# Attention step pipeline made one stage deeper (four probability buffers, new per-unit step schedule), with the forget-gate spread table moved to its own input

A Trainium2 kernel in raw Bass, reviewed for correctness before it was run.

## The reference

~~~python
import jax, jax.numpy as jnp
from jax import lax
import numpy as np
D_MODEL = 1024
BATCH = 1
SEQ = 512
DEPTH = 2
CHUNK = 64
HEAD_DIM = 64
ROPE_THETA = 10000.0
RMS_EPS = 1e-6
A_Q_HEADS = 8
A_KV_HEADS = 2
A_WINDOW = 128
A_WINDOW_CHUNKS = A_WINDOW // CHUNK
B_HEADS = 4
B_LEFT_CHUNKS = 8
REL_CLIP = 128
C_HEADS = 4
C_BLOCK = 128
D_FF = 2816
CONV_WIDTH = 3
A_Q = A_Q_HEADS * HEAD_DIM
A_KV = A_KV_HEADS * HEAD_DIM
B_HD = B_HEADS * HEAD_DIM
C_HD = C_HEADS * HEAD_DIM
IN_SPLITS = [A_Q, A_KV, A_KV, B_HD, B_HD, B_HD, C_HD, C_HD, C_HD, C_HEADS]
N_IN = sum(IN_SPLITS)
N_BRANCH = 3
kernel_name = "hybrid_gated_swa_chunkrel_fox_convglu"
def rmsnorm(x, g):
    xf = x.astype(jnp.float32)
    y = xf * lax.rsqrt(jnp.mean(xf * xf, axis=-1, keepdims=True) + RMS_EPS)
    return (y * g.astype(jnp.float32)).astype(x.dtype)
def rope(t, pos):
    d = t.shape[-1]
    inv = ROPE_THETA ** (-jnp.arange(0, d, 2, dtype=jnp.float32) / d)
    ang = pos[:, None] * inv[None, :]
    cos, sin = jnp.cos(ang)[:, None, :], jnp.sin(ang)[:, None, :]
    tf = t.astype(jnp.float32)
    t1, t2 = tf[..., : d // 2], tf[..., d // 2:]
    return jnp.concatenate([t1 * cos - t2 * sin, t2 * cos + t1 * sin], axis=-1).astype(t.dtype)
def chunk_band(t, n_prev):
    b, s, h, d = t.shape
    nc = s // CHUNK
    tc = t.reshape(b, nc, CHUNK, h, d)
    tp = jnp.pad(tc, ((0, 0), (n_prev, 0), (0, 0), (0, 0), (0, 0)))
    return jnp.concatenate([tp[:, j:j + nc] for j in range(n_prev + 1)], axis=2)
def band_valid(nc, n_prev):
    c = jnp.arange(nc)[:, None]
    kk = jnp.arange((n_prev + 1) * CHUNK)[None, :]
    return (c - n_prev + kk // CHUNK) >= 0
def swa_sink_attention(q, k, v, sinks):
    b, s, hq, d = q.shape
    nc = s // CHUNK
    g = hq // A_KV_HEADS
    n_prev = A_WINDOW_CHUNKS - 1
    qc = q.reshape(b, nc, CHUNK, A_KV_HEADS, g, d)
    kb, vb = chunk_band(k, n_prev), chunk_band(v, n_prev)
    logits = jnp.einsum('bnqhgd,bnkhd->bnhgqk', qc, kb).astype(jnp.float32) * (d ** -0.5)
    valid = band_valid(nc, n_prev)
    logits = jnp.where(valid[None, :, None, None, None, :], logits, -jnp.inf)
    sink = jnp.broadcast_to(sinks.astype(jnp.float32).reshape(1, 1, A_KV_HEADS, g, 1, 1),
                            logits.shape[:-1] + (1,))
    probs = jax.nn.softmax(jnp.concatenate([logits, sink], axis=-1), axis=-1)[..., :-1]
    out = jnp.einsum('bnhgqk,bnkhd->bnqhgd', probs.astype(v.dtype), vb)
    return out.reshape(b, s, hq * d)
def chunk_relpos_attention(q, k, v, rel_table):
    b, s, h, d = q.shape
    nc = s // CHUNK
    n_prev = B_LEFT_CHUNKS
    kw = (n_prev + 1) * CHUNK
    qc = q.reshape(b, nc, CHUNK, h, d)
    kb, vb = chunk_band(k, n_prev), chunk_band(v, n_prev)
    logits = jnp.einsum('bnqhd,bnkhd->bnhqk', qc, kb).astype(jnp.float32) * (d ** -0.5)
    rel = jnp.arange(CHUNK)[:, None] + n_prev * CHUNK - jnp.arange(kw)[None, :]
    idx = jnp.clip(rel, -REL_CLIP, REL_CLIP) + REL_CLIP
    bias = rel_table.astype(jnp.float32)[:, idx]
    logits = logits + bias[None, None]
    valid = band_valid(nc, n_prev)
    logits = jnp.where(valid[None, :, None, None, :], logits, -jnp.inf)
    probs = jax.nn.softmax(logits, axis=-1)
    out = jnp.einsum('bnhqk,bnkhd->bnqhd', probs.astype(v.dtype), vb)
    return out.reshape(b, s, h * d)
def forgetting_attention(q, k, v, log_f):
    b, s, h, d = q.shape
    nb = s // C_BLOCK
    F = jnp.cumsum(log_f, axis=1)
    Fk = F.transpose(0, 2, 1)
    qb = q.reshape(b, nb, C_BLOCK, h, d).transpose(1, 0, 2, 3, 4)
    Fqb = F.reshape(b, nb, C_BLOCK, h).transpose(1, 0, 3, 2)
    starts = jnp.arange(nb) * C_BLOCK
    key_pos = jnp.arange(s)
    def block(args):
        q_blk, Fq, t0 = args
        logits = jnp.einsum('bqhd,bshd->bhqs', q_blk, k).astype(jnp.float32) * (d ** -0.5)
        logits = logits + Fq[..., None] - Fk[:, :, None, :]
        qpos = t0 + jnp.arange(C_BLOCK)
        logits = jnp.where(key_pos[None, :] <= qpos[:, None], logits, -jnp.inf)
        p = jax.nn.softmax(logits, axis=-1)
        return jnp.einsum('bhqs,bshd->bqhd', p.astype(v.dtype), v)
    out = lax.map(block, (qb, Fqb, starts))
    return out.transpose(1, 0, 2, 3, 4).reshape(b, s, h * d)
def hybrid_mixer(xn, w_in, b_f, sinks, rel_table, w_gate, b_gate, w_br_a, w_br_b, w_br_c, w_out):
    b, s, _ = xn.shape
    u = xn @ w_in
    offs = [int(o) for o in np.cumsum(IN_SPLITS)[:-1]]
    qa, ka, va, qb, kb, vb, qc, kc, vc, fc = jnp.split(u, offs, axis=-1)
    pos = jnp.arange(s, dtype=jnp.float32)
    hd = HEAD_DIM
    qa = rope(qa.reshape(b, s, A_Q_HEADS, hd), pos)
    ka = rope(ka.reshape(b, s, A_KV_HEADS, hd), pos)
    ya = swa_sink_attention(qa, ka, va.reshape(b, s, A_KV_HEADS, hd), sinks)
    yb = chunk_relpos_attention(qb.reshape(b, s, B_HEADS, hd), kb.reshape(b, s, B_HEADS, hd),
                                vb.reshape(b, s, B_HEADS, hd), rel_table)
    log_f = jax.nn.log_sigmoid((fc + b_f).astype(jnp.float32))
    yc = forgetting_attention(qc.reshape(b, s, C_HEADS, hd), kc.reshape(b, s, C_HEADS, hd),
                              vc.reshape(b, s, C_HEADS, hd), log_f)
    gates = jax.nn.sigmoid(xn @ w_gate + b_gate).reshape(b, s, N_BRANCH, D_MODEL)
    merged = (gates[:, :, 0] * (ya @ w_br_a) + gates[:, :, 1] * (yb @ w_br_b)
              + gates[:, :, 2] * (yc @ w_br_c))
    return merged @ w_out
def conv_glu_ffn(xn, w_up, conv_w, conv_b, w_down):
    h = xn @ w_up
    s = h.shape[1]
    hp = jnp.pad(h, ((0, 0), (CONV_WIDTH - 1, 0), (0, 0)))
    hc = conv_b
    for j in range(CONV_WIDTH):
        hc = hc + hp[:, j:j + s] * conv_w[j]
    gate, up = jnp.split(hc, 2, axis=-1)
    return (jax.nn.silu(gate) * up) @ w_down
def setup_inputs(seed: int = 0) -> dict:
    key = jax.random.key(seed)
    ks = jax.random.split(key, 20)
    f32 = jnp.float32
    def nrm(k, shape, scale):
        return jax.random.normal(k, shape, f32) * scale
    L = DEPTH
    return {
        "x": nrm(ks[0], (BATCH, SEQ, D_MODEL), 1.0),
        "norm1_g": 1.0 + nrm(ks[1], (L, D_MODEL), 0.02),
        "w_in": nrm(ks[2], (L, D_MODEL, N_IN), D_MODEL ** -0.5),
        "b_f": 3.0 + nrm(ks[3], (L, C_HEADS), 0.5),
        "sinks": nrm(ks[4], (L, A_Q_HEADS), 0.5),
        "rel_bias": nrm(ks[5], (L, B_HEADS, 2 * REL_CLIP + 1), 0.1),
        "w_gate": nrm(ks[6], (L, D_MODEL, N_BRANCH * D_MODEL), D_MODEL ** -0.5),
        "b_gate": nrm(ks[7], (L, N_BRANCH * D_MODEL), 0.02),
        "w_br_a": nrm(ks[8], (L, A_Q, D_MODEL), A_Q ** -0.5),
        "w_br_b": nrm(ks[9], (L, B_HD, D_MODEL), B_HD ** -0.5),
        "w_br_c": nrm(ks[10], (L, C_HD, D_MODEL), C_HD ** -0.5),
        "w_out": nrm(ks[11], (L, D_MODEL, D_MODEL), D_MODEL ** -0.5),
        "norm2_g": 1.0 + nrm(ks[12], (L, D_MODEL), 0.02),
        "w_up": nrm(ks[13], (L, D_MODEL, 2 * D_FF), D_MODEL ** -0.5),
        "conv_w": nrm(ks[14], (L, CONV_WIDTH, 2 * D_FF), CONV_WIDTH ** -0.5),
        "conv_b": nrm(ks[15], (L, 2 * D_FF), 0.02),
        "w_down": nrm(ks[16], (L, D_FF, D_MODEL), D_FF ** -0.5),
        "final_g": 1.0 + nrm(ks[17], (D_MODEL,), 0.02),
    }
def reference(x, norm1_g, w_in, b_f, sinks, rel_bias, w_gate, b_gate, w_br_a, w_br_b, w_br_c,
              w_out, norm2_g, w_up, conv_w, conv_b, w_down, final_g):
    h = x
    for l in range(DEPTH):
        h = h + hybrid_mixer(rmsnorm(h, norm1_g[l]), w_in[l], b_f[l], sinks[l], rel_bias[l],
                             w_gate[l], b_gate[l], w_br_a[l], w_br_b[l], w_br_c[l], w_out[l])
        h = h + conv_glu_ffn(rmsnorm(h, norm2_g[l]), w_up[l], conv_w[l], conv_b[l], w_down[l])
    return rmsnorm(h, final_g)
_drawn_inputs = setup_inputs
def setup_inputs(seed=0):
    import zlib
    import numpy as np
    out = dict(_drawn_inputs(seed))
    spreads = {}
    factors = {'norm1_g': 5.404,
     'sinks': 8.0,
     'rel_bias': 6.722,
     'b_gate': 8.0,
     'norm2_g': 2.786,
     'final_g': 2.873}
    for name, (base, spread) in spreads.items():
        noise = np.random.default_rng([zlib.crc32(name.encode()), seed]).standard_normal(out[name].shape)
        drawn = base * np.exp(spread * noise) if base else spread * noise
        out[name] = __import__('jax').numpy.asarray(drawn.astype(out[name].dtype))
    for name, factor in factors.items():
        out[name] = (out[name] * factor).astype(out[name].dtype)
    return out
~~~

## The kernel before

This version passed the check below.

Parts that the change does not touch are left out, as marked.

~~~python
from contextlib import ExitStack
import concourse.bass as bass
import numpy as np
from concourse import mybir
F32 = mybir.dt.float32
F32R = mybir.dt.float32r
ACT = mybir.ActivationFunctionType
ALU = mybir.AluOpType
P = 128
L = 2
S = 512
D = 1024
C = D // P
T = S // P
HD = 64
Q_SCALE = HD ** -0.5
EPS = 1e-6
A_PAIRS, B_PAIRS, C_PAIRS = 4, 2, 2
PAIRS = A_PAIRS + B_PAIRS + C_PAIRS
REL_CLIP = 128
EXT = P + S
D_FF = 2816
FF = D_FF // P
HALVES = (12, 10)
NEG = -1e30
LOWEST = -3e38
RAW = 4
SPL = 2
SLOT = 8 * P
WIN = [("win", i) for i in range(18)]
GATES = [u for b in range(3) for p in range(C // 2)
         for u in (("gate", b, 2 * p), ("gate", b, 2 * p + 1), ("proj", b, p))]
WOUT = [("wout", m) for m in range(C)]
MIX = WIN + GATES + WOUT
NMIX = len(MIX)
NUP = 2 * FF
NDOWN = 2 * 2 * C
UNITS = NMIX + NUP + NDOWN
PROJ_K = (A_PAIRS, B_PAIRS, C_PAIRS)
PROJ_K0 = (0, A_PAIRS, A_PAIRS + B_PAIRS)
Q_WIN = {0: 0, 1: 1, 2: 2, 3: 3, 6: 4, 7: 5, 12: 6, 13: 7}
K_WIN = {4: 0, 8: 1, 9: 2, 14: 3, 15: 4}
V_WIN = {5: 0, 10: 1, 11: 2, 16: 3, 17: 4}
ROPE = [0, 1, 2, 3, 4]
V_AT = {7: 0, 12: 1, 13: 2, 18: 3, 19: 4}
AUG_AT = 15
REL_AT = 14
F_AT = 2
STEPS = [(p, t, s) for p in range(PAIRS) for t in range(T) for s in range(2)]
NSTEP = len(STEPS)
SPLIT_QK = [[("q", p, s, s) for s in range(2)] +
            [("k", max(0, p - 3), s, to) for s in range(2) for to in (s, 1 - s) if p == 0 or p >= A_PAIRS]
            for p in range(PAIRS)]
QK_AT = [sum(len(x) for x in SPLIT_QK[:p]) for p in range(PAIRS + 1)]
QK_UNIT = 6
FIRST_B = A_PAIRS * T * 2
FIRST_C = (A_PAIRS + B_PAIRS) * T * 2
def steps_per_unit():
    n = [0] * NMIX
    left = NSTEP + 3
    for u in range(NMIX):
        if u < 7:
            want = 0
        elif u < 18:
            want = 3
        elif u < 26:
            want = 2
        else:
            want = 1
        n[u] = min(want, left)
        left -= n[u]
    assert left == 0
    first = [sum(n[:u]) for u in range(NMIX)]
    return n, first
N_STEPS, STEP0 = steps_per_unit()
# ... lines 76 to 89 left out
AHEAD, INSIDE, GMIX = groups_of_mixer()
NBANK = 4
assert GMIX % NBANK == 0 and NMIX % SPL == 0 and NUP % RAW == 0 and NDOWN % RAW == 0
def const_array():
    i, j = np.arange(P)[:, None], np.arange(2 * P)[None, :]
    chunk = S // 8
    parts = {}
    parts["ident"] = np.eye(P)
    parts["mean"] = np.full((P, P), 1.0 / D)
    age = (i // chunk + 2) - j // chunk
    parts["mask_a"] = np.where((age == 0) | (age == 1), 0.0, NEG)
    parts["mask_b"] = np.where(j[:, :P] // chunk <= i // chunk, 0.0, NEG)
    parts["mask_c"] = np.concatenate([np.zeros((P, S - P)), np.where(j[:, :P] <= i, 0.0, NEG)], 1)
    spread = np.zeros((P, 2, 2, P))
    spread1 = np.zeros((P, 2))
    for f in range(4):
        for part in range(2):
            spread[f, 0, part, 32 * f + part] = 1.0
            spread[f, 1, part, 32 * f + 2 + part] = -1.0
            spread1[32 * f + 2 + part, 0] = spread1[32 * f + part, 1] = 1.0
    parts["spread"] = spread.reshape(P, 4 * P)
    parts["spread1"] = spread1
    parts["eps"] = np.full((P, 1), EPS)
    return np.concatenate([parts[n] for n in CONST_AT], 1).astype(np.float32)
CONST_AT, CONST_COLS = {}, 0
for _name, _n in (("ident", P), ("mean", P), ("mask_a", 2 * P), ("mask_b", P), ("mask_c", S), ("spread", 4 * P),
                  ("spread1", 2), ("eps", 1)):
    CONST_AT[_name] = (CONST_COLS, _n)
    CONST_COLS += _n
def rotary_table():
    inv = np.float32(10000.0) ** (-np.arange(0, HD, 2, dtype=np.float32) / np.float32(HD))
    ang = np.arange(S, dtype=np.float32)[None, :] * inv.astype(np.float32)[:, None]
    rows = np.tile(ang, (P // (HD // 2), 1)).astype(np.float64)
    return np.stack([np.cos(rows), np.sin(rows)], 1).astype(np.float32)
def qk_items(i):
    p, j = i // (2 * T) + 1, i % (2 * T) - 1
    return SPLIT_QK[p][j:j + 1] if p < PAIRS and j >= 0 else []
def width(step):
    p, t, _ = STEPS[step]
# ... lines 129 to 135 left out
def raw_dmas(n):
    if n < NMIX:
        u = MIX[n]
        return 2 if (u[0] == "win" and 0 < u[1] < 4) or (u[0] == "proj" and u[1] == 0) else 1
    return 1
RAW_PER_LAYER = [sum(raw_dmas(n) for n in range(UNITS) if raw_slot(n) == s) for s in range(RAW)]
RAW_AT_FFN = [sum(raw_dmas(n) for n in range(NMIX) if raw_slot(n) == s) for s in range(RAW)]
# ... lines 143 to 147 left out
def build(nc, A):
    with ExitStack() as ctx:
        def sb(name, shape, dt=F32):
            return ctx.enter_context(nc.sbuf_tensor(name, shape, dt))
        def ps(name):
            return ctx.enter_context(nc.psum_tensor(name, [P, S], F32))
        def sem(name):
            return ctx.enter_context(nc.semaphore(name))
# ... lines 156 to 162 left out
        v = sb("v", [P, 5, T, P])
        raw = sb("raw", [P, RAW, SLOT])
        whi = sb("whi", [P, SPL, SLOT], F32R)
        wlo = sb("wlo", [P, SPL, SLOT], F32R)
        rt = sb("rt", [P, S])
        tab = sb("tab", [P, 2, S])
        f_rows = sb("f_rows", [P, 2, S], F32R)
        spread = sb("spread", [4, 2, 2, P], F32R)
        rel = sb("rel", [P, 4, S])
        prob = [sb(f"prob{i}", [P, S]) for i in range(3)]
        probT = [sb(f"probT{i}", [P, S]) for i in range(2)]
        tmp = [sb(f"tmp{i}", [P, S]) for i in range(2)]
        consts = sb("consts", [P, CONST_COLS])
        def const(name):
            at, n = CONST_AT[name]
            return consts[:, at:at + n]
        ident, mean = const("ident"), const("mean")
        mask_a, mask_b, mask_c = const("mask_a"), const("mask_b"), const("mask_c")
        spread1, eps = const("spread1"), const("eps")
        gains = sb("gains", [P, (2 * L + 1) * C])
        conv = sb("conv", [P, L * 2 * FF * 4])
# ... lines 184 to 189 left out
        mx = sb("mx", [P, 4])
        nmx = sb("nmx", [P, 4])
        sums = sb("sums", [P, 4])
        sink_e = sb("sink_e", [P, 4])
        rsum = sb("rsum", [P, 4])
        hi_f = hg[:, 0].bitcast(F32)
        rel_ext = nc.dram_tensor("rel_ext", [L * 4, P, EXT], F32, kind="Internal").ap()
        x_in = q[:, :, :].rearrange("p c s -> p (c s)").rearrange("p (t d) -> p t d", t=T)
        out_st = x_in
        ext = k[0:8, 0:2, :].rearrange("p c s -> p (c s)")
        relr = k[0:8, 2, 0:2 * REL_CLIP + 1]
        sq = probT
        ssum = prob[2]
        f_lin, f_aux, f_min, f_cum = prob[0], prob[1], prob[2], probT[0]
        rot, vt = tmp
        q_st = [act2[:, p] for p in range(PAIRS)]
        f_part = [act2[0:4, PAIRS - 1, i, :] for i in range(2)]
        acc = [q[:, m, :] for m in range(6)] + [k[:, 0, :], v[:, 0].rearrange("p t d -> p (t d)")]
        MERGED_AT = [0, 1, 2, 3, 4, 5, 8, 9]
        def k_st(kc, s):
            return act2[:, PAIRS + 2 * (kc % 2) + s]
        HP = S + 2
# ... lines 212 to 215 left out
        bank = [ps(f"dense{i}") for i in range(NBANK)]
        bank_s = [ps("scores0"), ps("scores1")]
        bank_t = ps("turned")
        bank_y = ps("branch")
        raw_in = [sem(f"raw_in{i}") for i in range(RAW)]
        ident_in = sem("ident_in")
        gains_in = sem("gains_in")
        const_in = sem("const_in")
        x_in_s = [sem(f"x_in{i}") for i in range(4)]
        rel_in = sem("rel_in")
# ... lines 226 to 267 left out
        half_b = signal("half_b", 1)
        rel_m = signal("rel_m", 4)
        scores = signal("scores", NSTEP, 1)
        s_max = signal("s_max", NSTEP, 2)
        s_neg = signal("s_neg", NSTEP, 1)
        s_exp = signal("s_exp", NSTEP)
        s_tot = signal("s_tot", FIRST_B)
        s_rcp = signal("s_rcp", NSTEP)
        s_norm = signal("s_norm", NSTEP)
        turned = signal("turned", NSTEP, 3)
        p_t = signal("p_t", NSTEP, 1)
        pv = signal("pv", NSTEP, 2)
        y_hi = signal("y_hi", PAIRS)
        y_lo = signal("y_lo", PAIRS, 1)
        gate_x = signal("gate_x", 3 * C)
        gate_t = signal("gate_t", 3 * C, 1)
        prod = signal("prod", 2 * C)
        summed = signal("summed", 3 * C)
        m_hi = signal("m_hi", C)
# ... lines 287 to 296 left out
        glu_lo = signal("glu_lo", FF, 2)
        spread_r = sem("spread_r")
        y_fin = sem("y_fin")
        t_fin = sem("t_fin")
# ... lines 301 to 344 left out
        def _(sp):
# ... lines 346 to 413 left out
            def load_layer_head(l):
                wait_alone(sp, "sp", scores.sem, scores.at(l, -1))
                sp.dma_start(tab[:, :, :], A["rotary"]).then_inc(tab_in, 16)
                wait_alone(sp, "sp", wf_lo_s.sem, wf_lo_s.at(l, -1))
                sp.dma_start(wf[:, :, :], one(w_in[dsl(l, 1), :, :, 18 * P:18 * P + 4])).then_inc(wf_in, 16)
# ... lines 419 to 449 left out
            sp.wait_ge(stored, 2 * T * 16)
        @block.tensor
        def _(pe):
            mm = nc.tensor.matmul
            pe.sem_inc(used.sem, used.head)
            pe.sem_inc(turned.sem, turned.head)
            pe.sem_inc(pv.sem, pv.head)
            pe.sem_inc(scores.sem, scores.head)
            pe.sem_inc(v_turn.sem, v_turn.head)
            pe.wait_ge(ident_in, 16)
            for c in range(C):
                if c % 2 == 0:
                    pe.wait_ge(x_in_s[c // 2], 16)
                if c >= 4:
                    pe.wait_ge(h_new.sem, c - 3)
                for t in range(T):
                    last = nc.tensor.transpose(bank[c % 4][:, t * P:(t + 1) * P], x_in[:, t, c * P:(c + 1) * P],
                                               ident[:, :])
                last.then_inc(x_turned, 1)
            pe.wait_ge(const_in, 32)
            def split_mm(out, col, s, xhi, xlo, start, stop, m=P):
                a, b = whi[:, s, col:col + m], wlo[:, s, col:col + m]
                mm(out, a, xhi, start=start, stop=False)
                mm(out, a, xlo, start=False, stop=False)
                return mm(out, b, xhi, start=False, stop=stop)
            def bank_free(l, g):
                if g < NBANK:
                    pe.wait_ge(h_new.sem, h_new.at(l, g - NBANK))
                else:
                    sig, e = freed[g - NBANK]
                    pe.wait_ge(sig.sem, sig.at(l, e))
            def mean_squares(l, e):
                pe.wait_ge(ssum_done.sem, ssum_done.at(l, e * C - 1))
                mm(bank_t[:, :], mean, ssum[:, :], start=True, stop=True).then_inc(ms.sem, 1)
            def step_scores(l, i):
                p, t, s = STEPS[i]
# ... lines 486 to 489 left out
                forget = p >= A_PAIRS + B_PAIRS
                if s == 0 and t == 0:
                    pe.wait_ge(qk_lo.sem, qk_lo.at(l, QK_AT[p + 1] - 1))
                    if forget:
                        pe.wait_ge(aug.sem, aug.at(l, 1))
                b = bank_s[i % 2]
                n = max(w, 2 * P)
                a, kk = q_st[p][:, s, t * P:(t + 1) * P], k_st(kc, s)
# ... lines 498 to 501 left out
                    last = mm(b[:, 0:n], f_rows[f:f + 4, 0, t * P:(t + 1) * P], f_rows[f:f + 4, 1, 0:n],
                              start=False, stop=True)
                last.then_inc(scores.sem, 1)
            def step_turn(l, i):
                pe.wait_ge(s_norm.sem, s_norm.at(l, i))
                pe.wait_ge(p_t.sem, p_t.at(l, i - 1))
                if i == 0:
                    pe.wait_ge(v_done.sem, v_done.at(l, 0))
                for j in range(width(i) // P):
                    last = nc.tensor.transpose(bank_t[:, j * P:(j + 1) * P], prob[i % 3][:, j * P:(j + 1) * P],
                                               ident[:, :])
                last.then_inc(turned.sem, 1)
            def step_pv(l, i):
                p, t, s = STEPS[i]
                pe.wait_ge(p_t.sem, p_t.at(l, i))
                if (t, s) == (0, 0):
                    pe.wait_ge(y_lo.sem, y_lo.at(l, p - 1))
                vc = 0 if p < A_PAIRS else p - 3
                if (t, s) == (0, 0):
                    pe.wait_ge(v_done.sem, v_done.at(l, vc))
                nk = width(i) // P
                for j in range(nk):
                    last = mm(bank_y[s * HD:(s + 1) * HD, t * P:(t + 1) * P],
                              v[:, vc, t + 1 - nk + j, s * HD:(s + 1) * HD],
                              probT[i % 2][:, j * P:(j + 1) * P], start=j == 0, stop=j == nk - 1)
                last.then_inc(pv.sem, 1)
            def attention_step(l, i):
                if i < NSTEP:
                    step_scores(l, i)
                if 2 <= i < NSTEP + 2:
                    step_turn(l, i - 2)
                if 3 <= i:
                    step_pv(l, i - 3)
            def turn_v(l, c, out):
                pe.wait_ge(qkv.sem, qkv.at(l, [i for i in V_WIN if V_WIN[i] == c][0]))
                for t in range(T):
                    last = nc.tensor.transpose(out[:, t * P:(t + 1) * P], vt[:, t * P:(t + 1) * P], ident[:, :])
                return last
            def ahead(l, n):
                if n == F_AT:
                    pe.wait_ge(wf_lo_s.sem, wf_lo_s.at(l, 0))
                    pe.wait_ge(rms.sem, rms.at(l, 0))
                    for c in range(C):
                        mm(bank_t[0:4, :], wf_hi[:, c, :], hg[:, 0, c, :], start=c == 0, stop=False)
                        mm(bank_t[0:4, :], wf_hi[:, c, :], hg[:, 1, c, :], start=False, stop=False)
                        last = mm(bank_t[0:4, :], wf_lo[:, c, :], hg[:, 0, c, :], start=False, stop=c == C - 1)
                    last.then_inc(f_ps.sem, 1)
                if V_AT.get(n) == 0:
                    pe.wait_ge(f_x.sem, f_x.at(l, 0))
                    turn_v(l, 0, bank_t).then_inc(v_turn.sem, 1)
                for kind, c, g in AHEAD[n]:
                    bank_free(l, g)
# ... lines 554 to 556 left out
                    else:
                        pe.wait_ge(spread_r, 1)
                        pe.wait_ge(f_lo.sem, f_lo.at(l, 0))
                        mm(bank[g % 4][:, :], spread[:, c, 0, :], f_part[0], start=True, stop=False)
                        mm(bank[g % 4][:, :], spread[:, c, 1, :], f_part[1], start=False, stop=True).then_inc(group.sem, 1)
            def mixer_tiles(u):
                if u[0] in ("win", "gate"):
# ... lines 564 to 657 left out
        def _(act):
            fn = nc.scalar.activation
            act.sem_inc(p_t.sem, p_t.head)
            act.sem_inc(gate_t.sem, gate_t.head)
            def split_hi(l, n, s, r, arrived, cols):
                act.wait_ge(raw_in[r], arrived)
                act.wait_ge(used.sem, used.at(l, n - SPL))
                fn(whi[:, s, 0:cols], raw[:, r, 0:cols], ACT.Copy).then_inc(w_hi.sem, 1)
            def split_hi_mixer(l, n):
                split_hi(l, n, n % SPL, raw_slot(n), raw_value(l, n), unit_cols(MIX[n]))
            def split_hi_ffn(l, f, r, cols):
                split_hi(l, NMIX + f, r % SPL, r, raw_value_ffn(l, f, r), cols)
            def gained_hi(m, row, ready):
                act.wait_ge(h_new.sem, ready)
                fn(hg[:, 0, m, :], h[:, m, :], ACT.Copy, scale=gain(row, m)).then_inc(hg_hi.sem, 1)
            def square(m, ready, free_sq):
                act.wait_ge(h_new.sem, ready)
                if free_sq is not None:
                    act.wait_ge(ssum_done.sem, free_sq)
                fn(sq[m % 2][:, :], h[:, m, :], ACT.Square).then_inc(sq_done.sem, 1)
            def norm_chunk(l, e, m):
                row, ready = 2 * l + 1 + e, h_new.at(l, e * C + m)
                free_sq = ssum_done.at(l, e * C + m - 2) if m >= 2 else None
                if m < C - 1:
                    gained_hi(m, row, ready)
                square(m, ready, free_sq)
                if m == C - 1:
                    gained_hi(m, row, ready)
            def root(l, e):
                act.wait_ge(ms.sem, ms.at(l, e))
                fn(rt[:, :], bank_t[:, :], ACT.Sqrt, bias=eps).then_inc(rms.sem, 1)
            act.dma_start(ident, A["consts"][:, 0:P]).then_inc(ident_in, 16)
            act.dma_start(gains[:, :], A["gains"]).then_inc(gains_in, 16)
            act.dma_start(relr, A["rel_rev"]).then_inc(rel_in, 16)
            act.dma_start(consts[:, P:], A["consts"][:, P:]).then_inc(const_in, 16)
            act.dma_start(conv[:, :], A["conv"]).then_inc(const_in, 16)
            act.wait_ge(gains_in, 16)
            for c in range(C):
                gained_hi(c, 0, c + 1)
                square(c, c + 1, c - 1 if c >= 2 else None)
                if c == 1:
                    split_hi(0, 0, 0, 0, 16, SLOT)
            act.wait_ge(const_in, 32)
            fn(spread[:, :, :, :].rearrange("p c i n -> p (c i n)"), const("spread")[0:4, :], ACT.Copy).then_inc(spread_r, 1)
            def forget_abs(l):
                act.wait_ge(small_in, 16 * l + 16)
                act.wait_ge(f_x.sem, f_x.at(l, 0))
                fn(f_aux[0:4, :], f_lin[0:4, :], ACT.Abs, bias=small[0:4, 3 * C + 8:3 * C + 9]).then_inc(f_abs.sem, 1)
            def forget_exp(l):
                act.wait_ge(f_abs.sem, f_abs.at(l, 0))
                fn(f_aux[0:4, :], f_aux[0:4, :], ACT.Exp, scale=-1.0).then_inc(f_exp.sem, 1)
            def forget_log(l):
                act.wait_ge(f_exp.sem, f_exp.at(l, 0))
                fn(f_aux[0:4, :], f_aux[0:4, :], ACT.Ln, bias=1.0).then_inc(f_log.sem, 1)
            def forget_hi(l):
                act.wait_ge(f_sum.sem, f_sum.at(l, 0))
                fn(f_part[0], f_cum[0:4, :], ACT.Copy).then_inc(f_hi.sem, 1)
            def split_qk_hi(l, item):
                kind, c, s, to = item
# ... lines 717 to 719 left out
                if kind == "q":
                    fn(q_st[c][r, s, :], q[r, c, :], ACT.Copy).then_inc(qk_hi.sem, 1)
                else:
                    fn(k_st(c, s)[to * HD:(to + 1) * HD, 0, :], k[r, c, :], ACT.Copy).then_inc(qk_hi.sem, 1)
            def step_exp(l, i):
                p, _, s = STEPS[i]
                w, r = width(i), i % 4
                act.wait_ge(s_neg.sem, s_neg.at(l, i))
                if p < A_PAIRS:
                    head = p + A_PAIRS * s
                    fn(sink_e[:, r:r + 1], small[:, 3 * C + head:3 * C + head + 1], ACT.Exp, bias=nmx[:, r:r + 1])
                fn(prob[i % 3][:, 0:w], prob[i % 3][:, 0:w], ACT.Exp, bias=nmx[:, r:r + 1],
                   accum_out=sums[:, r:r + 1]).then_inc(s_exp.sem, 1)
            def step_copy(l, i):
                w = width(i)
                act.wait_ge(turned.sem, turned.at(l, i))
                act.wait_ge(pv.sem, pv.at(l, i - 2))
                fn(probT[i % 2][:, 0:w], bank_t[:, 0:w], ACT.Copy).then_inc(p_t.sem, 1)
            def branch_hi(l, p):
                act.wait_ge(pv.sem, pv.at(l, 8 * p + 7))
                fn(act2[:, p, 0, :], bank_y[:, :], ACT.Copy).then_inc(y_hi.sem, 1)
            def attention_step(l, i):
                if 2 <= i < NSTEP + 2:
                    step_copy(l, i - 2)
                if 3 <= i and (i - 3) % 8 == 7:
                    branch_hi(l, (i - 3) // 8)
                if i < NSTEP:
                    step_exp(l, i)
                for item in qk_items(i):
                    split_qk_hi(l, item)
            def rotate(l, n):
                g = INSIDE[n][0]
                act.wait_ge(used.sem, used.at(l, n))
                if n > 0:
                    act.wait_ge(qkv.sem, qkv.at(l, n - 1))
                scale = Q_SCALE if n in Q_WIN else 1.0
                for r in range(4):
                    src, sign = (r + 1, -scale) if r % 2 == 0 else (r - 1, scale)
                    last = fn(rot[32 * r:32 * r + 32, :], bank[g % 4][32 * src:32 * src + 32, :], ACT.Copy, scale=sign)
                last.then_inc(rotated.sem, 1)
            def merged_hi(l, m):
                act.wait_ge(summed.sem, summed.at(l, 2 * C + m))
                fn(act2[:, MERGED_AT[m], 0, :], acc[m], ACT.Copy, scale=0.5).then_inc(m_hi.sem, 1)
            def after(l, n):
                u = MIX[n]
                if u[0] == "win" and u[1] in ROPE:
                    rotate(l, n)
                if u[0] == "gate":
# ... lines 768 to 771 left out
                    t = tmp[u[2] % 2]
                    fn(t[:, :], t[:, :], ACT.Tanh, scale=0.5, bias=gate_b[:, e:e + 1]).then_inc(gate_t.sem, 1)
                if u[0] == "proj" and u[1] == 2:
                    for m in (2 * u[2], 2 * u[2] + 1):
                        merged_hi(l, m)
# ... lines 777 to 779 left out
            def conv_tap2(l, i, jj, pair):
                act.wait_ge(hp.sem, hp.at(l, 2 * pair + i))
                act.wait_ge(glu_lo.sem, glu_lo.at(l, pair - 2))
                fn(cv[i][jj], hpad[i][jj][:, 2:HP], ACT.Identity, scale=cpar(l, i * FF + pair, 2),
                   bias=cpar(l, i * FF + pair, 3)).then_inc(tap2.sem, 1)
            def up_pair(l, half, j, jj, before):
                f, pair = UP0[half] + 2 * j, PAIR0[half] + j
# ... lines 787 to 795 left out
            def gated(l, half, j, jj):
                pair = PAIR0[half] + j
                conv_tap2(l, 1, jj, pair)
                act.wait_ge(tap0.sem, tap0.at(l, 2 * pair))
                fn(th[jj], cv[0][jj], ACT.Tanh, scale=0.5).then_inc(tanh.sem, 1)
                act.wait_ge(glu.sem, glu.at(l, pair))
                fn(act2[:, dsl(j, 1), 0, :].rearrange("p c s -> p (c s)"), th[jj], ACT.Copy).then_inc(glu_hi.sem, 1)
            with act.Fori(0, L) as l:
                for n in range(NMIX):
# ... lines 805 to 808 left out
                    if n == 0:
                        act.wait_ge(wf_in, 16 * l + 16)
                        fn(wf_hi[:, :, :], wf[:, :, :], ACT.Copy).then_inc(wf_hi_s.sem, 1)
                        root(l, 0)
                    if n > 0:
# ... lines 814 to 851 left out
            act.wait_ge(ms.sem, ms.at(L, 0))
            fn(stat[:, 0, :], bank_t[:, 0:T], ACT.Sqrt, bias=eps).then_inc(rms.sem, 1)
            act.wait_ge(rrms_fin, 1)
            for i in range(1, 2 * T, 2):
                act.wait_ge(t_fin, i + 1)
                fn(out_st[:, i // 2, S:2 * S], bank[i % 4][:, :], ACT.Copy, scale=stat[:, 1, i // 2:i // 2 + 1]).then_inc(o_fin_a, 1)
        @block.vector
        def _(dve):
# ... lines 860 to 907 left out
            def forget_x(l):
                dve.wait_ge(f_ps.sem, f_ps.at(l, 0))
                ve.tensor_tensor(f_lin[0:4, :], bank_t[0:4, :], rt[0:4, :], ALU.mult).then_inc(f_x.sem, 1)
            def forget_sum(l):
                dve.wait_ge(f_abs.sem, f_abs.at(l, 0))
# ... lines 913 to 919 left out
            def mask_rel(l):
                dve.wait_ge(relrow_in, 64 * l + 64)
                for i in range(4):
                    ve.tensor_tensor(rel[:, i, S - P:S], rel[:, i, S - P:S], mask_b, ALU.add).then_inc(rel_m.sem, 1)
            def forget_lo(l):
                dve.wait_ge(f_hi.sem, f_hi.at(l, 0))
# ... lines 926 to 937 left out
            def step_max(l, i):
                p, t, s = STEPS[i]
                w, r = width(i), i % 4
                if i == FIRST_B:
                    dve.wait_ge(rel_m.sem, rel_m.at(l, 3))
                if p < A_PAIRS:
                    bias = mask_a[:, 2 * P - w:2 * P]
                elif p < A_PAIRS + B_PAIRS:
                    bias = rel[:, 2 * (p - A_PAIRS) + s, S - w:S]
                else:
                    bias = mask_c[:, S - w:S]
                dve.wait_ge(scores.sem, scores.at(l, i))
                wait_alone(dve, "dve", turned.sem, turned.at(l, i - 3))
                ve.tensor_tensor_reduce(out=prob[i % 3][:, 0:w], in0=bank_s[i % 2][:, 0:w], in1=bias, scale=1.0,
                                        scalar=LOWEST, op0=ALU.add, op1=ALU.max,
                                        accum_out=mx[:, r:r + 1]).then_inc(s_max.sem, 1)
                dve.wait_ge(s_max.sem, s_max.at(l, i))
                if p < A_PAIRS:
                    head = p + A_PAIRS * s
                    if i == 0:
                        dve.wait_ge(small_in, 16 * l + 16)
                    ve.tensor_scalar(nmx[:, r:r + 1], mx[:, r:r + 1], small[:, 3 * C + head:3 * C + head + 1], -1.0,
                                     ALU.max, ALU.mult).then_inc(s_neg.sem, 1)
                else:
                    ve.tensor_scalar(nmx[:, r:r + 1], mx[:, r:r + 1], -1.0, None, ALU.mult).then_inc(s_neg.sem, 1)
            def step_norm(l, i):
                p, _, _ = STEPS[i]
                w, r = width(i), i % 4
                dve.wait_ge(s_exp.sem, s_exp.at(l, i))
                if p < A_PAIRS:
                    ve.tensor_tensor(sums[:, r:r + 1], sums[:, r:r + 1], sink_e[:, r:r + 1], ALU.add).then_inc(s_tot.sem, 1)
                    dve.wait_ge(s_tot.sem, s_tot.at(l, i))
                ve.reciprocal(rsum[:, r:r + 1], sums[:, r:r + 1]).then_inc(s_rcp.sem, 1)
                dve.wait_ge(s_rcp.sem, s_rcp.at(l, i))
                ve.tensor_scalar(prob[i % 3][:, 0:w], prob[i % 3][:, 0:w], rsum[:, r:r + 1], None,
                                 ALU.mult).then_inc(s_norm.sem, 1)
            def branch_lo(l, p):
                dve.wait_ge(y_hi.sem, y_hi.at(l, p))
                ve.tensor_tensor(act2[:, p, 1, :], bank_y[:, :], act2[:, p, 0, :].bitcast(F32),
                                 ALU.subtract).then_inc(y_lo.sem, 1)
            def attention_step(l, i):
                if i < NSTEP:
                    step_max(l, i)
                if 1 <= i < NSTEP + 1:
                    step_norm(l, i - 1)
                if 3 <= i and (i - 3) % 8 == 7:
                    branch_lo(l, (i - 3) // 8)
                for item in qk_items(i - 1):
                    p = (i - 1) // (2 * T) + 1
                    split_qk_lo(l, QK_AT[p] + SPLIT_QK[p].index(item), item)
            def ahead(l, n):
                if n == F_AT:
                    forget_x(l)
                if V_AT.get(n) == 0:
                    dve.wait_ge(v_turn.sem, v_turn.at(l, 0))
                    ve.tensor_copy(v[:, 0].rearrange("p t d -> p (t d)"), bank_t[:, :]).then_inc(v_done.sem, 1)
                for kind, c, g in AHEAD[n]:
                    if kind == "v":
                        dve.wait_ge(v_turn.sem, v_turn.at(l, c))
                        ve.tensor_copy(v[:, c].rearrange("p t d -> p (t d)"), bank[g % 4][:, :]).then_inc(v_done.sem, 1)
                    else:
                        dve.wait_ge(group.sem, group.at(l, c))
                        ve.tensor_scalar(f_rows[:, c, :], bank[g % 4][:, :], spread1[:, c:c + 1], None,
                                         ALU.add).then_inc(aug.sem, 1)
            def after(l, n):
                u, g = MIX[n], INSIDE[n][0]
                b = bank[g % 4]
                if u[0] == "wout" and u[1] > 0:
                    norm_lo(l, u[1] - 1, u[1] - 1, 2 * l + 1)
                if u[0] != "proj":
                    dve.wait_ge(used.sem, used.at(l, n))
                if u[0] == "win":
                    i = u[1]
                    if i in ROPE:
                        scale = Q_SCALE if i in Q_WIN else 1.0
                        dst = q[:, Q_WIN[i], :] if i in Q_WIN else k[:, K_WIN[i], :]
                        dve.wait_ge(rotated.sem, rotated.at(l, i))
                        ve.scalar_tensor_tensor(out=dst, in0=b[:, :], scalar=scale, in1=tab[:, 0, :],
                                                op0=ALU.mult, op1=ALU.mult).then_inc(rope_cos.sem, 1)
                        ve.tensor_tensor(rot[:, :], rot[:, :], tab[:, 1, :], ALU.mult).then_inc(rope_sin.sem, 1)
                        dve.wait_ge(rope_cos.sem, rope_cos.at(l, i))
                        dve.wait_ge(rope_sin.sem, rope_sin.at(l, i))
                        ve.tensor_tensor(dst, dst, rot[:, :], ALU.add).then_inc(qkv.sem, 1)
                    elif i in Q_WIN:
                        ve.scalar_tensor_tensor(out=q[:, Q_WIN[i], :], in0=b[:, :], scalar=Q_SCALE, in1=rt[:, :],
                                                op0=ALU.mult, op1=ALU.mult).then_inc(qkv.sem, 1)
# ... lines 1024 to 1087 left out
            def down_evac(l, half, u, m):
                if half == 1 and m > 0:
                    norm_lo(l, C + m - 1, m - 1, 2 * l + 2)
                dve.wait_ge(used.sem, used.at(l, NMIX + DOWN0[half] + u))
                ve.tensor_tensor(h[:, m, :], h[:, m, :], bank[m % NBANK][:, :],
                                 ALU.add).then_inc(h_new.sem if half else h_mid.sem, 1)
            def up_pair(l, half, j, jj, before, before2):
                f = UP0[half] + 2 * j
                if not (half == 0 and isinstance(j, int) and j == 0):
                    split_lo_ffn(l, f, 2 * jj, SLOT)
                if before2:
                    gated_lo(l, half, j - 2, jj)
                elif before and half == 0:
                    reciprocal_rms(l, 1)
                    ve.memset(pads[:, :, 0:2], 0.0).then_inc(pad0.sem, 1)
# ... lines 1103 to 1105 left out
                if before:
                    taps(l, half, 0, j - 1, 1 - jj)
                    hp_evac(l, half, 1, j - 1, 1 - jj)
                elif half == 1:
                    down_evac(l, 0, 2 * C - 1, C - 1)
                split_lo_ffn(l, f + 1, 2 * jj + 1, SLOT)
                if before:
                    gated(l, half, j - 1, 1 - jj)
                if before or half == 1:
                    hp_evac(l, half, 0, j, jj)
            def halve_gate_bias(l):
                dve.wait_ge(small_in, 16 * l + 16)
                ve.tensor_scalar(gate_b[:, :], small[:, 0:3 * C], 0.5, None, ALU.mult).then_inc(half_b.sem, 1)
            dve.wait_ge(const_in, 32)
            with dve.Fori(0, L) as l:
                for n in range(NMIX):
                    if n + 1 < NMIX:
                        split_lo_mixer(l, n + 1)
                    else:
                        split_lo_ffn(l, 0, 0, SLOT)
                    if n == 0:
                        dve.wait_ge(wf_hi_s.sem, wf_hi_s.at(l, 0))
                        ve.tensor_tensor(wf_lo[:, :, :], wf[:, :, :], wf_hi[:, :, :].bitcast(F32),
# ... lines 1129 to 1178 left out
            for c in range(C):
                dve.wait_ge(sq_done.sem, sq_done.at(L, c - C))
                ve.tensor_scalar(h[:, c, :], h[:, c, :], gain(2 * L, c), None, ALU.mult).then_inc(y_fin, 1)
            dve.wait_ge(rms.sem, rms.at(L, 0))
            ve.reciprocal(stat[:, 1, :], stat[:, 0, :]).then_inc(rrms_fin, 1)
# ... lines 1184 to 1207 left out
def kernel(**inputs):
    import concourse.bacc as bacc
    from concourse.bass_utils import run_bass_kernel_spmd
    a = {name: np.ascontiguousarray(x) for name, x in inputs.items()}
    def chunks(x):
        x = x.reshape(*x.shape[:-1], -1, P)
        return np.moveaxis(x, -1, 0)
    norms = np.stack([a["norm1_g"], a["norm2_g"]], 1).reshape(2 * L, D)
    small = np.zeros((L, P, 3 * C + 9), np.float32)
    small[:, :, 0:3 * C] = np.moveaxis(chunks(a["b_gate"]), 0, 1)
    small[:, :, 3 * C:3 * C + 8] = a["sinks"][:, None, :]
    small[:, 0:4, 3 * C + 8] = a["b_f"]
    conv = np.concatenate([a["conv_w"], a["conv_b"][:, None, :]], 1)
    conv = np.moveaxis(chunks(conv), 2, 3).reshape(P, -1)
    first = np.concatenate([a["w_in"][:, :, h * HD:(h + 1) * HD] for h in (0, A_PAIRS)], 2)
    arrays = {
        "x": a["x"], "w_in": a["w_in"], "w_first": np.concatenate([first, first[:1]], 0), "w_gate": a["w_gate"], "w_br_a": a["w_br_a"], "w_br_b": a["w_br_b"],
        "w_br_c": a["w_br_c"], "w_out": a["w_out"], "w_up": a["w_up"], "w_down": a["w_down"],
        "gains": chunks(np.concatenate([norms, a["final_g"][None]], 0)).reshape(P, -1),
        "conv": conv, "small": small,
        "rel_rev": a["rel_bias"][:, :, ::-1].reshape(L * 4, 2 * REL_CLIP + 1),
        "consts": const_array(), "rotary": rotary_table(),
    }
    nc = bacc.Bacc("TRN2", target_bir_lowering=False, num_devices=1)
    aps = {}
    for name, x in arrays.items():
        arrays[name] = np.ascontiguousarray(x)
        aps[name] = nc.dram_tensor(f"in_{name}", x.shape, F32, kind="ExternalInput").ap()
    aps["out"] = nc.dram_tensor("out_0", (1, S, D), F32, kind="ExternalOutput").ap()
    build(nc, aps)
    r = run_bass_kernel_spmd(nc, [{f"in_{n}": x for n, x in arrays.items()}], core_ids=[0])
    return r.results[0]["out_0"]
~~~

## The change

The change lets the transpose and probability-times-value stages trail the score stage by three and four steps instead of two and three. The tensor engine then no longer waits on a normalisation that has only just been issued. A fourth `prob` buffer carries the extra step in flight. Its 2 KiB per partition comes from taking the 512-column spread table out of `consts` and staging it at start-up in four rows of `v`. The number of steps per weight unit is adjusted so that attention still ends before the last branch's projections.

~~~diff
--- before.py
+++ after.py
@@ -47,8 +47,10 @@
 REL_AT = 14
 F_AT = 2
 STEPS = [(p, t, s) for p in range(PAIRS) for t in range(T) for s in range(2)]
 NSTEP = len(STEPS)
+TURN, PV = 3, 4
+NPROB = TURN + 1
 SPLIT_QK = [[("q", p, s, s) for s in range(2)] +
             [("k", max(0, p - 3), s, to) for s in range(2) for to in (s, 1 - s) if p == 0 or p >= A_PAIRS]
             for p in range(PAIRS)]
 QK_AT = [sum(len(x) for x in SPLIT_QK[:p]) for p in range(PAIRS + 1)]
@@ -56,15 +58,15 @@
 FIRST_B = A_PAIRS * T * 2
 FIRST_C = (A_PAIRS + B_PAIRS) * T * 2
 def steps_per_unit():
     n = [0] * NMIX
-    left = NSTEP + 3
+    left = NSTEP + PV
     for u in range(NMIX):
         if u < 7:
             want = 0
         elif u < 18:
             want = 3
-        elif u < 26:
+        elif u < 28:
             want = 2
         else:
             want = 1
         n[u] = min(want, left)
@@ -99,24 +101,27 @@
     age = (i // chunk + 2) - j // chunk
     parts["mask_a"] = np.where((age == 0) | (age == 1), 0.0, NEG)
     parts["mask_b"] = np.where(j[:, :P] // chunk <= i // chunk, 0.0, NEG)
     parts["mask_c"] = np.concatenate([np.zeros((P, S - P)), np.where(j[:, :P] <= i, 0.0, NEG)], 1)
-    spread = np.zeros((P, 2, 2, P))
     spread1 = np.zeros((P, 2))
+    for f in range(4):
+        for part in range(2):
+            spread1[32 * f + 2 + part, 0] = spread1[32 * f + part, 1] = 1.0
+    parts["spread1"] = spread1
+    parts["eps"] = np.full((P, 1), EPS)
+    return np.concatenate([parts[n] for n in CONST_AT], 1).astype(np.float32)
+CONST_AT, CONST_COLS = {}, 0
+for _name, _n in (("ident", P), ("mean", P), ("mask_a", 2 * P), ("mask_b", P), ("mask_c", S),
+                  ("spread1", 2), ("eps", 1)):
+    CONST_AT[_name] = (CONST_COLS, _n)
+    CONST_COLS += _n
+def spread_array():
+    spread = np.zeros((4, 2, 2, P), np.float32)
     for f in range(4):
         for part in range(2):
             spread[f, 0, part, 32 * f + part] = 1.0
             spread[f, 1, part, 32 * f + 2 + part] = -1.0
-            spread1[32 * f + 2 + part, 0] = spread1[32 * f + part, 1] = 1.0
-    parts["spread"] = spread.reshape(P, 4 * P)
-    parts["spread1"] = spread1
-    parts["eps"] = np.full((P, 1), EPS)
-    return np.concatenate([parts[n] for n in CONST_AT], 1).astype(np.float32)
-CONST_AT, CONST_COLS = {}, 0
-for _name, _n in (("ident", P), ("mean", P), ("mask_a", 2 * P), ("mask_b", P), ("mask_c", S), ("spread", 4 * P),
-                  ("spread1", 2), ("eps", 1)):
-    CONST_AT[_name] = (CONST_COLS, _n)
-    CONST_COLS += _n
+    return spread.reshape(4, 4 * P)
 def rotary_table():
     inv = np.float32(10000.0) ** (-np.arange(0, HD, 2, dtype=np.float32) / np.float32(HD))
     ang = np.arange(S, dtype=np.float32)[None, :] * inv.astype(np.float32)[:, None]
     rows = np.tile(ang, (P // (HD // 2), 1)).astype(np.float64)
@@ -168,9 +173,9 @@
         tab = sb("tab", [P, 2, S])
         f_rows = sb("f_rows", [P, 2, S], F32R)
         spread = sb("spread", [4, 2, 2, P], F32R)
         rel = sb("rel", [P, 4, S])
-        prob = [sb(f"prob{i}", [P, S]) for i in range(3)]
+        prob = [sb(f"prob{i}", [P, S]) for i in range(NPROB)]
         probT = [sb(f"probT{i}", [P, S]) for i in range(2)]
         tmp = [sb(f"tmp{i}", [P, S]) for i in range(2)]
         consts = sb("consts", [P, CONST_COLS])
         def const(name):
@@ -197,8 +202,9 @@
         x_in = q[:, :, :].rearrange("p c s -> p (c s)").rearrange("p (t d) -> p t d", t=T)
         out_st = x_in
         ext = k[0:8, 0:2, :].rearrange("p c s -> p (c s)")
         relr = k[0:8, 2, 0:2 * REL_CLIP + 1]
+        spread_in = v[0:4, 0].rearrange("p t d -> p (t d)")
         sq = probT
         ssum = prob[2]
         f_lin, f_aux, f_min, f_cum = prob[0], prob[1], prob[2], probT[0]
         rot, vt = tmp
@@ -273,9 +279,9 @@
         s_exp = signal("s_exp", NSTEP)
         s_tot = signal("s_tot", FIRST_B)
         s_rcp = signal("s_rcp", NSTEP)
         s_norm = signal("s_norm", NSTEP)
-        turned = signal("turned", NSTEP, 3)
+        turned = signal("turned", NSTEP, NPROB)
         p_t = signal("p_t", NSTEP, 1)
         pv = signal("pv", NSTEP, 2)
         y_hi = signal("y_hi", PAIRS)
         y_lo = signal("y_lo", PAIRS, 1)
@@ -465,9 +471,9 @@
                 for t in range(T):
                     last = nc.tensor.transpose(bank[c % 4][:, t * P:(t + 1) * P], x_in[:, t, c * P:(c + 1) * P],
                                                ident[:, :])
                 last.then_inc(x_turned, 1)
-            pe.wait_ge(const_in, 32)
+            pe.wait_ge(const_in, 48)
             def split_mm(out, col, s, xhi, xlo, start, stop, m=P):
                 a, b = whi[:, s, col:col + m], wlo[:, s, col:col + m]
                 mm(out, a, xhi, start=start, stop=False)
                 mm(out, a, xlo, start=False, stop=False)
@@ -507,9 +513,9 @@
                 pe.wait_ge(p_t.sem, p_t.at(l, i - 1))
                 if i == 0:
                     pe.wait_ge(v_done.sem, v_done.at(l, 0))
                 for j in range(width(i) // P):
-                    last = nc.tensor.transpose(bank_t[:, j * P:(j + 1) * P], prob[i % 3][:, j * P:(j + 1) * P],
+                    last = nc.tensor.transpose(bank_t[:, j * P:(j + 1) * P], prob[i % NPROB][:, j * P:(j + 1) * P],
                                                ident[:, :])
                 last.then_inc(turned.sem, 1)
             def step_pv(l, i):
                 p, t, s = STEPS[i]
@@ -527,12 +533,12 @@
                 last.then_inc(pv.sem, 1)
             def attention_step(l, i):
                 if i < NSTEP:
                     step_scores(l, i)
-                if 2 <= i < NSTEP + 2:
-                    step_turn(l, i - 2)
-                if 3 <= i:
-                    step_pv(l, i - 3)
+                if TURN <= i < NSTEP + TURN:
+                    step_turn(l, i - TURN)
+                if PV <= i:
+                    step_pv(l, i - PV)
             def turn_v(l, c, out):
                 pe.wait_ge(qkv.sem, qkv.at(l, [i for i in V_WIN if V_WIN[i] == c][0]))
                 for t in range(T):
                     last = nc.tensor.transpose(out[:, t * P:(t + 1) * P], vt[:, t * P:(t + 1) * P], ident[:, :])
@@ -690,16 +696,17 @@
             act.dma_start(gains[:, :], A["gains"]).then_inc(gains_in, 16)
             act.dma_start(relr, A["rel_rev"]).then_inc(rel_in, 16)
             act.dma_start(consts[:, P:], A["consts"][:, P:]).then_inc(const_in, 16)
             act.dma_start(conv[:, :], A["conv"]).then_inc(const_in, 16)
+            act.dma_start(spread_in, A["spread"]).then_inc(const_in, 16)
             act.wait_ge(gains_in, 16)
             for c in range(C):
                 gained_hi(c, 0, c + 1)
                 square(c, c + 1, c - 1 if c >= 2 else None)
                 if c == 1:
                     split_hi(0, 0, 0, 0, 16, SLOT)
-            act.wait_ge(const_in, 32)
-            fn(spread[:, :, :, :].rearrange("p c i n -> p (c i n)"), const("spread")[0:4, :], ACT.Copy).then_inc(spread_r, 1)
+            act.wait_ge(const_in, 48)
+            fn(spread[:, :, :, :].rearrange("p c i n -> p (c i n)"), spread_in, ACT.Copy).then_inc(spread_r, 1)
             def forget_abs(l):
                 act.wait_ge(small_in, 16 * l + 16)
                 act.wait_ge(f_x.sem, f_x.at(l, 0))
                 fn(f_aux[0:4, :], f_lin[0:4, :], ACT.Abs, bias=small[0:4, 3 * C + 8:3 * C + 9]).then_inc(f_abs.sem, 1)
@@ -727,9 +734,9 @@
                 act.wait_ge(s_neg.sem, s_neg.at(l, i))
                 if p < A_PAIRS:
                     head = p + A_PAIRS * s
                     fn(sink_e[:, r:r + 1], small[:, 3 * C + head:3 * C + head + 1], ACT.Exp, bias=nmx[:, r:r + 1])
-                fn(prob[i % 3][:, 0:w], prob[i % 3][:, 0:w], ACT.Exp, bias=nmx[:, r:r + 1],
+                fn(prob[i % NPROB][:, 0:w], prob[i % NPROB][:, 0:w], ACT.Exp, bias=nmx[:, r:r + 1],
                    accum_out=sums[:, r:r + 1]).then_inc(s_exp.sem, 1)
             def step_copy(l, i):
                 w = width(i)
                 act.wait_ge(turned.sem, turned.at(l, i))
@@ -738,12 +745,12 @@
             def branch_hi(l, p):
                 act.wait_ge(pv.sem, pv.at(l, 8 * p + 7))
                 fn(act2[:, p, 0, :], bank_y[:, :], ACT.Copy).then_inc(y_hi.sem, 1)
             def attention_step(l, i):
-                if 2 <= i < NSTEP + 2:
-                    step_copy(l, i - 2)
-                if 3 <= i and (i - 3) % 8 == 7:
-                    branch_hi(l, (i - 3) // 8)
+                if TURN <= i < NSTEP + TURN:
+                    step_copy(l, i - TURN)
+                if PV <= i and (i - PV) % 8 == 7:
+                    branch_hi(l, (i - PV) // 8)
                 if i < NSTEP:
                     step_exp(l, i)
                 for item in qk_items(i):
                     split_qk_hi(l, item)
@@ -946,10 +953,10 @@
                     bias = rel[:, 2 * (p - A_PAIRS) + s, S - w:S]
                 else:
                     bias = mask_c[:, S - w:S]
                 dve.wait_ge(scores.sem, scores.at(l, i))
-                wait_alone(dve, "dve", turned.sem, turned.at(l, i - 3))
-                ve.tensor_tensor_reduce(out=prob[i % 3][:, 0:w], in0=bank_s[i % 2][:, 0:w], in1=bias, scale=1.0,
+                wait_alone(dve, "dve", turned.sem, turned.at(l, i - NPROB))
+                ve.tensor_tensor_reduce(out=prob[i % NPROB][:, 0:w], in0=bank_s[i % 2][:, 0:w], in1=bias, scale=1.0,
                                         scalar=LOWEST, op0=ALU.add, op1=ALU.max,
                                         accum_out=mx[:, r:r + 1]).then_inc(s_max.sem, 1)
                 dve.wait_ge(s_max.sem, s_max.at(l, i))
                 if p < A_PAIRS:
@@ -968,9 +975,9 @@
                     ve.tensor_tensor(sums[:, r:r + 1], sums[:, r:r + 1], sink_e[:, r:r + 1], ALU.add).then_inc(s_tot.sem, 1)
                     dve.wait_ge(s_tot.sem, s_tot.at(l, i))
                 ve.reciprocal(rsum[:, r:r + 1], sums[:, r:r + 1]).then_inc(s_rcp.sem, 1)
                 dve.wait_ge(s_rcp.sem, s_rcp.at(l, i))
-                ve.tensor_scalar(prob[i % 3][:, 0:w], prob[i % 3][:, 0:w], rsum[:, r:r + 1], None,
+                ve.tensor_scalar(prob[i % NPROB][:, 0:w], prob[i % NPROB][:, 0:w], rsum[:, r:r + 1], None,
                                  ALU.mult).then_inc(s_norm.sem, 1)
             def branch_lo(l, p):
                 dve.wait_ge(y_hi.sem, y_hi.at(l, p))
                 ve.tensor_tensor(act2[:, p, 1, :], bank_y[:, :], act2[:, p, 0, :].bitcast(F32),
@@ -979,10 +986,10 @@
                 if i < NSTEP:
                     step_max(l, i)
                 if 1 <= i < NSTEP + 1:
                     step_norm(l, i - 1)
-                if 3 <= i and (i - 3) % 8 == 7:
-                    branch_lo(l, (i - 3) // 8)
+                if PV <= i and (i - PV) % 8 == 7:
+                    branch_lo(l, (i - PV) // 8)
                 for item in qk_items(i - 1):
                     p = (i - 1) // (2 * T) + 1
                     split_qk_lo(l, QK_AT[p] + SPLIT_QK[p].index(item), item)
             def ahead(l, n):
@@ -1115,9 +1122,9 @@
                     hp_evac(l, half, 0, j, jj)
             def halve_gate_bias(l):
                 dve.wait_ge(small_in, 16 * l + 16)
                 ve.tensor_scalar(gate_b[:, :], small[:, 0:3 * C], 0.5, None, ALU.mult).then_inc(half_b.sem, 1)
-            dve.wait_ge(const_in, 32)
+            dve.wait_ge(const_in, 48)
             with dve.Fori(0, L) as l:
                 for n in range(NMIX):
                     if n + 1 < NMIX:
                         split_lo_mixer(l, n + 1)
@@ -1225,9 +1232,9 @@
         "w_br_c": a["w_br_c"], "w_out": a["w_out"], "w_up": a["w_up"], "w_down": a["w_down"],
         "gains": chunks(np.concatenate([norms, a["final_g"][None]], 0)).reshape(P, -1),
         "conv": conv, "small": small,
         "rel_rev": a["rel_bias"][:, :, ::-1].reshape(L * 4, 2 * REL_CLIP + 1),
-        "consts": const_array(), "rotary": rotary_table(),
+        "consts": const_array(), "rotary": rotary_table(), "spread": spread_array(),
     }
     nc = bacc.Bacc("TRN2", target_bir_lowering=False, num_devices=1)
     aps = {}
     for name, x in arrays.items():
~~~

## The check

The check is the build for the chip, then a run in the instruction-level simulator with its race detector on. The run must end, and the outputs must be finite and agree with the reference within bounds. The ways it can end:

A. it passes
B. a data race: two accesses to the same memory (SBUF, PSUM or DRAM) that nothing orders, a PSUM bank conflict among them
C. a semaphore race: a wait that different increments can meet, or an increment or clear that is not ordered with a wait and can change what the wait sees
D. deadlock or hang: instructions wait on each other for ever, whether the build finds the cycle, the simulator stops, or the run times out
E. NaN or inf turns up in an output or on the way
F. wrong values: finite, but they differ from the reference by more than the check allows
G. a read of memory that was never written or still holds another tile's data, or an access out of bounds
H. the build refuses the kernel: no space, an operand or instruction that the hardware rules do not allow, or a check of the builder such as low-precision accumulation
I. the chip stops the program with an error

## The review, before the run

**`prob` ring (most changed).** `step_max(i)` on VectorE writes `prob[i % NPROB]`. ScalarE exponentiates it in place, VectorE normalises it, and the PE transposes it in `step_turn(i)`. Reuse is guarded by `turned.at(l, i - NPROB)`, and every `i % 3` shown has become `i % NPROB`. `step_turn(i-4)` runs at PE step i-1, so this wait of VectorE at step i is only on an earlier PE step. With lag 3, steps i-3 to i occupy four different buffers. `signal("turned", NSTEP, NPROB)` raises the head to 4, and `pe.sem_inc(turned.sem, turned.head)` follows it, so index -4 stays covered on the first trip.

**Cycle check at step i.**
- PE runs `scores(i)`, `turn(i-3)` and `pv(i-4)`.
- `turn(i-3)` needs `s_norm(i-3)` from VectorE step i-2, one step looser than before. It also needs `p_t(i-4)` from ScalarE step i-1.
- `pv(i-4)` needs the same `p_t(i-4)`.
- ScalarE's `step_copy(i-3)` needs `turned(i-3)` from PE step i and `pv(i-5)` from PE step i-1.
- `branch_hi` needs `pv(i-4)` from PE step i. `branch_lo` follows `y_hi`.

No wait points forward. The pair boundary keeps its relation: `y_lo(p)` comes at step 8p+11 and the next pair's first `pv` at 8p+12.

**Two-deep and four-deep buffers.** `probT[i % 2]` is guarded by `pv.at(l, i - 2)`, and `bank_t` by `p_t.at(l, i - 1)`. The copy-to-PV distance is still one step. `mx`, `nmx`, `sums`, `sink_e` and `rsum` have four slots. Their life ends at `step_norm`, whose lag did not change.

**Step counts.** The total is 64 + 4 = 68. Units 7–17 take 33, units 18–27 take 20 and units 28–42 take 15, so `left` reaches 0. The tail works: i = 66 runs the last turn, and i = 67 runs `pv(63)`, `branch_hi(7)` and `branch_lo(7)`. `qk_items` is empty there.

**Branch outputs against projections.**
- `y_lo(3)` is at step 35, unit 19; the first A projection is unit 20.
- `y_lo(5)` is at step 51, unit 27; the first B projection is unit 32.
- `y_lo(7)` is at step 67, unit 42; the first C projection is unit 44.

The A case is tightest, but its producer is still in an earlier unit.

**Aliases.** `ssum`, `f_lin`, `f_aux` and `f_min` stay on `prob[0..2]`; `prob[3]` has no visible alias. Their later writes come after `branch_lo(7)`, which follows `pv(63)` and so every transpose. `acc[4]` and `acc[5]` overwrite `q[4]` and `q[5]` at unit 26; their splits end by step 39. `acc[7]` overwrites `v[:, 0]` at unit 29; its last reader, `pv(31)`, is at step 35. The y writes to `act2[:, p]` follow all scores of pair p.

**Spread staging.** `spread_in` is `[4, 512]`, matching `spread_array()`, and the DMA fills all of it. ScalarE reads it after `const_in` reaches 48, which is exactly three DMAs of 16. The waits shown on PE, ScalarE and VectorE all moved to 48. The first write of `v[:, 0]` follows `v_turn(0)`. That follows `f_x`, then `f_ps`, then the PE's wait on `rms`, which ScalarE signals after the spread copy. The reuse is therefore ordered.

**Table layout and space.** `CONST_AT` and `const_array()` drop the same entry, and nothing shown still asks for `const("spread")`. `consts` shrinks by 512 columns and `prob` grows by 512, so the SBUF total is unchanged. `arrays` gains `"spread"`, so `A["spread"]` exists.

**Uninitialised reads and numerics.** Each step writes columns `0:w` of its buffer and transposes only those. The arithmetic and the table values are unchanged.

**Least trusted place.** The unshown lines deserve the least trust. A remaining `const_in` wait of 32 would be ambiguous, and a hard-coded lag or three-way use of `prob` would break. Nothing visible suggests either.

Chances: A 90%, B 3%, C 2%, D 2%, E 0.5%, F 1%, G 0.5%, H 1%, I 0%.

Forecast: A.

## The result

The version passed the check.

## An earlier try

An earlier version of this change deadlocked:

~~~text
DeadlockException: Deadlock detected!
simulate(): machine quiescent with 19 timeline(s) still parked — deadlock:
  core 0 I-10446: parked on SemWait { wait: SyncWait { sync_type: semaphore, id: 127, ant_name: Some("sq_done"), wait_mode: sem_ge_reg, wait_value: None, wait_reg: Some("Pool_tmp_10443") }, receive_overhead_ns: 8 }
  core 0 I-3531: parked on DeviceAcquire { device: Engine { engine: PE, component: WAIT_STAGE }, role: OTHER, parts: DeviceParts { mask: 65535, mode: 0 } }
  core 0 I-3531: parked on SemWait { wait: SyncWait { sync_type: semaphore, id: 167, ant_name: Some("y_lo"), wait_mode: sem_ge_reg, wait_value: None, wait_reg: Some("PE_tmp_3528") }, receive_overhead_ns: 29 }
  core 0 I-3532: parked on DeviceAcquire { device: Engine { engine: PE, component: WAIT_STAGE }, role: OTHER, parts: DeviceParts { mask: 65535, mode: 0 } }
  core 0 I-3533: parked on DeviceAcquire { device: Engine { engine: PE, component: WAIT_STAGE }, role: OTHER, parts: DeviceParts { mask: 65535, mode: 0 } }
  core 0 I-3534: parked on DeviceAcquire { device: Engine { engine: PE, component: WAIT_STAGE }, role: OTHER, parts: DeviceParts { mask: 65535, mode: 0 } }
[cut]
~~~

From that version to this one:

~~~diff
--- before.py
+++ after.py
@@ -59,19 +59,19 @@
 FIRST_C = (A_PAIRS + B_PAIRS) * T * 2
 def steps_per_unit():
     n = [0] * NMIX
     left = NSTEP + PV
     for u in range(NMIX):
         if u < 7:
             want = 0
         elif u < 18:
             want = 3
-        elif u < 26:
+        elif u < 28:
             want = 2
         else:
             want = 1
         n[u] = min(want, left)
         left -= n[u]
     assert left == 0
     first = [sum(n[:u]) for u in range(NMIX)]
     return n, first
 N_STEPS, STEP0 = steps_per_unit()
~~~

## Which parts matter

Each of these was run through the same check:

- the change without its part at lines 531 to 701 (from `if 2 <= i < NSTEP + 2:`) of the kernel before: was refused by the build ("IndexError: list index out of range /   line 639, in _: mixer_unit(l, n) /   line 596, in mixer_unit: attention_step(l, STEP0[n] + done)")
- the change without its part at lines 731 to 951 (from `fn(prob[i % 3][:, 0:w], prob[i % 3][:, 0:w], ACT.Exp, bias=nmx[:, r:r `) of the kernel before: read memory that it had not written, or went out of bounds ("RuntimeError: Attempt to read data for sbuf tensor prob3 (id: 23) accessed memory that's uninitialized")

## Why

The change passed. Two places carry the most risk: the step schedule, and the agreement of the three attention engines on lag and buffer index.

**Schedule against projections.** `MIX` has 18 `win` units, then three branches of twelve units each in the order gate, gate, proj. The projections are therefore units 20, 23, 26, 29 (A), 32 to 41 (B) and 44 to 53 (C). The last branch's projection needs `y_lo(7)`. That needs `y_hi(7)` from `branch_hi`, which waits on `pv.at(l, 8 * p + 7)`, that is `pv(63)`. With `PV` at 4 all three fall in step 67.

- Kernel before: 67 steps. Units 7–17 take 33, units 18–25 take 16, and the other 18 go one per unit to units 26–43. Its last step, 66, held `pv(63)` in unit 43, one unit before 44.
- Earlier try: 68 steps with `u < 26`. The last 19 go to units 26–44, so step 67 lands in unit 44, the first C projection.
- This version: 68 steps with `elif u < 28:`. Units 18–27 take 20 and the last 15 go to units 28–42, so step 67 is in unit 42.

The earlier try deadlocked with the PE parked on `y_lo`, and the only line between it and this version is that threshold. A and B had margin in it: `y_lo(3)` at step 35 in unit 19 before unit 20, and `y_lo(5)` at step 51 in unit 28 before unit 32. Only C lost its margin.

In code order, unit 44 held both the projection, which needs `y_lo(7)`, and step 67 with `pv(63)`, `branch_hi(7)` and `branch_lo(7)`, which produce it. If the PE reaches the projection's wait before that step, it waits for a chain that begins with its own later `step_pv`. The interleaving inside a unit and the projection's own wait are in lines left out, so the log and the arithmetic point to this unit but do not fix the exact order. The parked Pool wait on `sq_done` reads as downstream of this. `assert left == 0` holds under both thresholds, so it could not catch the slip.

**The same lag on every engine.** The run without lines 531 to 701, which hold the PE's lag and also ScalarE's staging of the spread table, was refused with `IndexError: list index out of range` inside `attention_step`. There are 68 steps, and the old `if 3 <= i: step_pv(l, i - 3)` asks at i = 67 for `STEPS[64]`, while `STEPS` ends at 63.

**The same ring size on every user.** The run without lines 731 to 951 left `step_exp` and `step_max` on `i % 3` while `step_norm` and the transposes used `i % NPROB`. It also left ScalarE's `attention_step` on the old lag and the VectorE wait at `turned.at(l, i - 3)`. The simulator then reported a read of uninitialised `prob3`. In code order `step_norm(3)` is the first to touch it, before `step_turn(3)`, which waits on `s_norm`. In the passing version `step_max` fills columns `0:w` before any reader.

**Reuse of a `prob` buffer.** `turned.at(l, i - NPROB)` orders the overwrite after the transpose. `turn(i-4)` sits in PE step i-1, so the wait looks backwards. The head of `turned` grew to `NPROB` with it. Leaving the head at 3 was not run.

**Spread staging.** Three DMAs share `const_in`, and the waits shown are for 48. The Trainium skill's "DMA: Bandwidth & Descriptors" says that with several transfers on one semaphore an intermediate value does not tell which bytes have landed. A wait of 32 could therefore pass with part of any of the three still missing (not run). `v[:, 0]` is first overwritten after `v_turn(0)`, which follows the PE's wait on `rms`. ScalarE signals `rms` after the copy out of `spread_in`.

The evidence does not show whether the deeper pipeline saves time, nor whether two units of margin at C are needed where one served before.

## On a chip

No run on a chip is shown, so the time saved and the behaviour under real engine timing stay open. The Trainium skill's "PSUM — Partial Sum Buffer" says that accesses by two engines to one bank and quadrant at once raise an error and can return wrong data; in the attention steps shown, semaphores order `bank_t`, `bank_y` and the read of each score bank. Any wait of the PE before it rewrites a score bank is in the left-out lines, which rest only on the simulator pass.

## The review in hindsight

The forecast was right. The deciding step was the comparison of branch outputs with projections in unit numbers: "`y_lo(7)` is at step 67, unit 42; the first C projection is unit 44." That comparison separates this version from the earlier try, whose step 67 falls in unit 44 itself. The other counts also hold: 33 + 20 + 15 = 68, `y_lo(3)` in unit 19 and `y_lo(5)` in unit 27.

The ring reasoning matches the left-out runs. "every `i % 3` shown has become `i % NPROB`" is the property whose absence gave the uninitialised read of `prob3`. The tail check, "i = 67 runs `pv(63)`", is the one that the mixed-lag build failed with an `IndexError`.

One real weakness is the ranking. The review named "the unshown lines" as the least trusted place and treated the schedule as settled. It did not ask why the threshold moved from 26 to 28. Recounting with the old threshold would have put step 67 in unit 44 and shown that this edit is what keeps `y_lo(7)` ahead of the first C projection.

## What to carry to other kernels

When a software pipeline gets one stage deeper, recompute in which outer unit the last step lands, and compare it with the first unit that consumes the result. An assertion that all steps are placed says nothing about order: here it held for a schedule that deadlocked. Change the lag and the ring size on every engine together, because a mixed lag indexed past the step list and a mixed modulus read a buffer that nothing had written.
